# A change to a kernel

A Trainium2 kernel in raw Bass. Each change is traced through the code before it is run; then its result is given, and at the end why.

## The inputs

From the reference program:

~~~python
D_MODEL = 1024
BATCH = 1
SEQ = 512
DEPTH = 1
HEAD_DIM = 64
FOX_HEADS = 8
NSA_HEADS = 8
NSA_KV_HEADS = 2
CMP_BLOCK = 32
CMP_STRIDE = 16
CMP_HIDDEN = 256
SLC_BLOCK = 64
SLC_TOPK = 16
WINDOW = 512
Q_BLOCK = 128
N_GROUPS = 4
EXPERTS_PER_GROUP = 4
N_EXPERTS = N_GROUPS * EXPERTS_PER_GROUP
TOP_K_IN_GROUP = 2
D_EXPERT = 512
RMS_EPS = 1e-6
NEG_INF = -1e30
FORCE_SCORE = 1e4
FOX_W = FOX_HEADS * HEAD_DIM
NSA_W = NSA_HEADS * HEAD_DIM
NSA_KV_W = NSA_KV_HEADS * HEAD_DIM
IN_COLS = (FOX_W, FOX_W, FOX_W, FOX_HEADS,
           NSA_W, NSA_KV_W, NSA_KV_W, NSA_KV_W, NSA_KV_W, NSA_KV_W, NSA_KV_W, 3 * NSA_HEADS,
           D_MODEL, D_MODEL)
D_IN = sum(IN_COLS)
GRID_W = 64
EPS = 1e-6
NEG_INF_2 = -1e30
NA_HEADS = 8
NA_HEAD_DIM = 64
NA_WIN_H = 8
NA_WIN_W = 16
NA_QBLOCK_W = 16
NA_BAND_W = NA_QBLOCK_W + NA_WIN_W
NA_WIDTH = NA_HEADS * NA_HEAD_DIM
MLA_HEADS = 8
MLA_QK_NOPE = 64
MLA_QK_ROPE = 32
MLA_V_DIM = 64
MLA_Q_LORA = 256
MLA_KV_LORA = 128
MLA_QBLOCK = 128
def setup_inputs(seed=0):
    out = dict(first_inputs(seed))
    for name, value in second_inputs(seed + 1).items():
        if name != "x":
            out[name + "_2"] = value
    return out
def setup_inputs(seed=0):
    import zlib
    import numpy as np
    out = dict(_drawn_inputs(seed))
    spreads = {}
    factors = {'fox_q_g': 8.0,
     'fox_k_g': 4.316,
     'nsa_q_g': 8.0,
     'nsa_k_g': 7.517,
     'cmp_k_pos': 2.889,
     'b_group': 2.86,
     'b_router': 8.0,
     'mla_q_norm_g_2': 2.893,
     'ffn2_post_g_2': 3.368}
    for name, (base, spread) in spreads.items():
        noise = np.random.default_rng([zlib.crc32(name.encode()), seed]).standard_normal(out[name].shape)
        drawn = base * np.exp(spread * noise) if base else spread * noise
        out[name] = __import__('jax').numpy.asarray(drawn.astype(out[name].dtype))
    for name, factor in factors.items():
        out[name] = (out[name] * factor).astype(out[name].dtype)
    return out
~~~

## The kernel

This version passes the check below. Parts that the changes do not touch are left out, as marked.

~~~python
import numpy as np
P = 128
T, D = 512, 1024
NT = T // P
KD = D // P
H, DH = 8, 64
NE, NG, EPG, FE = 16, 4, 4, 512
NSLOT_BLOCKS = (2 * T + NE * (P - 1)) // P
F = 2816
NF = F // P
NCMP = 31
NEG = -1e30
RING = 3
SLOT = 4096
LAG = 3
CONSTS = {}
# ... lines 17 to 23 left out
def shape_constants():
# ... lines 25 to 47 left out
    for c0, band in ((0, 0), (16, 8), (48, 32)):
        col = c0 + np.arange(16)
# ... lines 50 to 56 left out
def weight_blocks(w):
    def chunks(m, c0, c1, cols):
        return m[c0 * P:c1 * P, cols].rearrange("(c p) n -> p c n", p=P)
    blocks = {}
    w_in, w_in2 = w["w_in"][0], w["w_in_2"][0]
    first = []
    for lo in (0, 512, 1024, 1544, 2056):
# ... lines 64 to 67 left out
    for lo in (2848, 3360):
        first.append([(0, 512, chunks(w_in, 0, 8, slice(lo, lo + 512)))])
    first.append([(0, 1024, chunks(w["w_fox_up"][0], 0, 4, slice(0, 1024)))])
    for lo in (3872, 4384):
        first.append([(0, 512, chunks(w_in, 0, 8, slice(lo, lo + 512)))])
    first.append([(0, 1024, chunks(w["w_nsa_up"][0], 0, 4, slice(0, 1024)))])
    for lo in (0, 512):
# ... lines 75 to 77 left out
    for lo, hi in ((0, 512), (512, 1024), (1024, 1536), (1536, 1952)):
        mid.append([(0, hi - lo, chunks(w_in2, 0, 8, slice(lo, hi)))])
    mid.append([(0, 768, chunks(w["mla_w_uq_2"][0], 0, 2, slice(0, 768))),
                (1536, 1024, chunks(w["mla_w_ukv_2"][0], 0, 1, slice(0, 1024)))])
# ... lines 82 to 101 stand in the diff
        return nc.alloc_sbuf_tensor(name, shape, dt)
# ... lines 103 to 111 stand in the diff
    rstd = sb("rstd", [P, 32])
    small = sb("small", [P, 1000])
    isml = sb("isml", [P, 64], i32)
    sums = sb("sums", [P, 8])
    nmax = sb("nmax", [P, 8])
    rr = sb("rr", [P, 8])
# ... lines 118 to 124 stand in the diff
        ap = arena[:, at:at + n]
        if len(shape) == 2:
            ap = ap.rearrange("p (a b) -> p a b", a=shape[0])
        if len(shape) == 3:
            ap = ap.rearrange("p (a b c) -> p a b c", a=shape[0], b=shape[1])
        return ap
    def c_(name):
        at, width = CONSTS[name]
# ... lines 133 to 147 left out
    PT = hn[:, :, :].rearrange("p (u a) b -> p u (a b)", u=2).rearrange("p u (j q) -> p u j q", j=4)
# ... lines 149 to 160 left out
    pos_raw = hn[0:32, 0, 0:P]
    gate_sig = carve(0, NT, D)
    mixtmp = carve(4096, 2, 512)
    Xb, XT = carve(0, D), carve(1024, KD, P)
    sg, hb, HTs, Yb = carve(2048, 512), carve(2560, 512), carve(3072, 4, P), carve(3584, D)
# ... lines 166 to 173 stand in the diff
    z3 = carve(13312, NT, 416)
    PB2 = carve(14976, 4, T)
    tab2 = carve(17024, 2, 768)
    sq_na = carve(18560, 4, T)
    rpbs = carve(20608, 64)
# ... lines 179 to 184 left out
    ps = [psum[:, i, :] for i in range(8)]
    Xs = nc.dram_tensor("x_slots", (24 * P, D), f32, kind="Internal").ap()
    Ys = nc.dram_tensor("y_slots", (NSLOT_BLOCKS * P, D), f32, kind="Internal").ap()
    Rp = nc.dram_tensor("rpb_padded", (H * 15, 64), f32, kind="Internal").ap()
    names = """x_in const_in moe_load0 moe_load1 moe_load2 y_stored load0 load1 load2 load3 gain_in0 gain_in1 gain_used head_gain_in pos_in misc_in cn_gain_in
        route_in hn_ready ht_psum ht_ready var_ready root_ready dve_step act_step pool_step
        sumsq z_psum z_evac sq_done sq_used head_ready tr_psum tr_evac k2_ready pos_psum pos_evac cmp_psum
        pos_bias_ready gelu_done cmp2_psum kcn_ready kcn_psum kct_ready
        fox_u fox_l lf_ready gate_raw gates_ready cum_psum cum_ready
# ... lines 194 to 200 stand in the diff
    loaded = [s[f"load{i}"] for i in range(RING)]
    blocks = weight_blocks(w)
    def place(n):
        return n % RING, n // RING
    def released(n, i=0):
        if n < 6:
            return s["z_psum"], 4 * n + 4
        if n < 8:
# ... lines 209 to 221 stand in the diff
        return (s["mla_psum"], 16) if k == 4 else (s["o2_psum"], 8 * (k - 4))
    def arrived(pe, n, i=0):
        slot, use = place(n)
        pe.wait_ge(loaded[slot], 32 * (use + 1) + 32 * i)
# ... lines 226 to 231 stand in the diff
    def half(ap, h):
        return ap[64 * (h % 2):64 * (h % 2) + 64]
    def make_phase(name):
        units, steps, groups, pairs = [], [], [], []
        if name == "first":
# ... lines 237 to 239 left out
        for g, (kind, h) in enumerate(heads):
            groups.append(dict(kind=kind, h=h, first=len(steps)))
            branches = {"fox": ("fox",), "nsa": ("slc", "win", "cmp"), "na": ("na",), "mla": ("mla",)}[kind]
            for br in branches:
                u = len(units)
                unit = dict(pair=g // 2, pv=[], last_of_pair=(br == branches[-1] and h % 2 == 1))
# ... lines 246 to 248 left out
                if kind in ("fox", "nsa") and br != "cmp":
# ... lines 250 to 255 left out
                    for i in range(NT):
                        n = P * (i + 1)
                        steps.append(dict(
# ... lines 259 to 262 left out
                            blocks=[(P * j, P) for j in range(i + 1)], rows=P, dst=P * i))
                    for j in range(NT):
                        unit["pv"].append((v_of(j), (j, P * j, T), (P * j, T), first_br and j == 0, last_br and j == NT - 1))
                elif br == "cmp":
                    for i in range(NT):
                        steps.append(dict(
                            u=u, g=g, lhsT=half(nqT, h)[:, h // 2, P * i:P * i + P], rhs=half(kcT, h)[:, kv, :],
                            keys=NCMP, mask=False, tab=None, const_tab=None, shift=512 + NCMP * i, first=i == 0,
                            last=i == NT - 1, gate=gates[:, 24 * i + 3 * h:24 * i + 3 * h + 1],
                            blocks=[(0, NCMP)], rows=NCMP, dst=P * i))
                    unit["pv"].append((vcmp[:, 64 * kv:64 * kv + 64], (0, 0, T), (0, T), False, True))
                elif kind == "na":
                    q_of = half(qT2, h)[:, h // 2, :]
                    k_of = half(kT2, h)[:, h // 2, :].rearrange("p (r c) -> p r c", r=8)
                    for b in range(4):
                        band = (0, 8, 24, 32)[b]
                        steps.append(dict(
                            u=u, g=g, lhsT=q_of[:, P * b:P * b + P], rhs=k_of[:, :, band:band + 32], keys=256,
                            mask=False, tab=None, const_tab=None, shift=256 * (0, 1, 1, 2)[b], first=b == 0,
                            last=b == 3, gate=None, blocks=[(0, P), (P, P)], rows=P, dst=P * b))
# ... lines 283 to 293 left out
        for unit in units:
            unit["h"] = 0
        at = 0
# ... lines 297 to 305 left out
        ph.update(n0=n_steps, u0=n_units, p0=n_pairs)
# ... lines 307 to 356 left out
    def attend_dve(dve, ph, evac, tables=None):
# ... lines 358 to 366 left out
        for m in range(len(steps) + LAG + 1):
            if m < len(steps):
# ... lines 369 to 379 left out
                nc.vector.tensor_tensor_reduce(
                    out=ph["pb"][:, (n0 + m) % 4, 0:n], in0=ps[(n0 + m) % 3][:, 0:n], in1=bias_of(ph, st), scale=-1.0,
                    scalar=3e38, op0=ALU.add, op1=ALU.min, accum_out=nmax[:, k:k + 1]).then_inc(s["scored"], 1)
# ... lines 383 to 387 left out
    def attend_act(act, ph, evac=None, tables=None):
# ... lines 389 to 391 left out
        for m in range(len(steps) + LAG + 1):
# ... lines 393 to 403 left out
            if 0 <= m - LAG < len(steps):
# ... lines 405 to 410 left out
                nj, rows = len(st["blocks"]), st["rows"]
                src = ps[3 + (n0 + n) % 2][0:rows, 0:P * nj].rearrange("p (j q) -> p j q", j=nj)
# ... lines 413 to 432 left out
    first, na, mla = phases
    def free_tab(eng, ph, g):
        if g >= 2:
            eng.wait_ge(s["scored"], ph["n0"] + ph["groups"][g - 1]["first"])
    def counter():
        return [0]
    def last_block(eng):
        return eng.value_load(isml[0:1, 32:33], min_val=2 * T // P - 1, max_val=NSLOT_BLOCKS - 1)
    block = nc.Block()
    with block, nc.allow_non_contiguous_dma(reason="gains of heads and outputs, a column each"):
        @block.sync
        def _(sp):
            def load(n, pieces, wait=None, sem_of=loaded):
                slot = place(n)[0]
                landed = sem_of[slot] if sem_of is loaded else moe_loaded[(n - AT_MOE) % RING]
                if n >= RING:
                    sem, value = wait or released(n - RING)
                    sp.wait_ge(sem, value)
                if len(pieces) == 1:
                    at, width, src = pieces[0]
                    k = src.shape[1] // 2
                    pieces = [(at, width, src[:, 0:k, :]), (at + k * width, width, src[:, k:, :])]
                for at, width, src in pieces:
                    k, cols = src.shape[1], src.shape[2]
                    if width == 288 and cols == 8:
                        dst = ring[:, slot, 0:k * width].rearrange("p (c n) -> p c n", c=k)[:, :, at:at + cols]
# ... lines 459 to 468 stand in the diff
            for n, pieces in enumerate(blocks["first"]):
                load(n, pieces)
            def expert(b):
                return sp.value_load(isml[0:1, ds(8 + b, 1)] if not isinstance(b, int) else isml[0:1, 8 + b:9 + b],
                                     min_val=0, max_val=NE - 1)
            def expert_weights(k, name, e, wait):
                load(AT_MOE + k, [(0, 512 if name != "w_down" else 1024,
                                   w[name][0][ds(e, 1), :, :].rearrange("o (c p) f -> p (o c) f", p=P))],
                     wait=wait, sem_of=moe_loaded)
            sp.wait_ge(s["routed"], 1)
            last = last_block(sp)
# ... lines 480 to 485 left out
            expert_weights(4, "w_down", e0, (s["gu_psum"], 2))
            with sp.Fori(2, last + 1) as b:
                e = expert(b)
                expert_weights(5, "w_gate", e, (s["gu_psum"], 2 * b - 1))
                expert_weights(6, "w_up", e, (s["gu_psum"], 2 * b))
# ... lines 491 to 511 stand in the diff
            sp.wait_ge(s["out_dma"], 16 * NT)
        @block.gpsimd
        def _(pool):
# ... lines 515 to 548 left out
            for g, last in enumerate((4, 8, 16, 24)):
                pool.wait_ge(s["z_evac"], last)
# ... lines 551 to 578 left out
            for k in range(2):
                for t in range(NT):
                    pool.indirect_dma_start(Xs[:, :], bass.IndirectOffsetOnAxis(ap=isml[:, 4 * k + t:4 * k + t + 1], axis=0),
                                            hn[:, t, :], None).then_inc(s["scattered"], 16)
# ... lines 583 to 586 left out
            last = last_block(pool)
            with pool.Fori(1, last + 1) as b:
                pool.wait_ge(s["xtr_psum"], 2 * b + 2)
                pool.dma_start(Xb, Xs[ds(P * b + P, P), :]).then_inc(s["x_slot"], 16)
                pool.wait_ge(s["yb_ready"], b)
                pool.dma_start(Ys[ds(P * b - P, P), :], Yb).then_inc(s["y_out"], 16)
            pool.wait_ge(s["yb_ready"], last + 1)
            pool.dma_start(Ys[ds(P * last, P), :], Yb).then_inc(s["y_out"], 16)
            pool.wait_ge(s["y_stored"], 1)
            for t in range(NT):
                for k in range(2):
                    n = 2 * t + k
                    if n >= 4:
                        pool.wait_ge(s["res_ready" if k else "y_used"], (4 if k else 0) + t - 1)
                    pool.indirect_dma_start(Yg[:, n % 4, :], None, Ys[:, :], bass.IndirectOffsetOnAxis(
# ... lines 602 to 608 stand in the diff
            pool.wait_ge(s["rpb_in"], 16)
            pool.dma_start(Rp, rpbs[0:120, :]).then_inc(s["rpb_out"], 16)
            pool.wait_ge(s["rpb_out"], 16)
            for h in range(H):
                for r in range(8):
                    src = bass.AP(tensor=Rp.tensor, offset=Rp.offset + 64 * (15 * h + r), ap=[[1, 16], [64, 8], [1, 48]])
# ... lines 615 to 628 left out
        def _(pe):
# ... lines 630 to 642 left out
            pe.wait_ge(s["ht_ready"], 8)
            def project(n, sem, cols, job):
                arrived(pe, n)
                wv = slot_view(n, 8, cols)
# ... lines 647 to 717 left out
            pe.wait_ge(s["pt_ready"], len(first["steps"]))
# ... lines 719 to 736 left out
            pe.wait_ge(s["ht_ready"], 16)
# ... lines 738 to 744 left out
            pe.wait_ge(s["ht_ready"], 24)
# ... lines 746 to 765 left out
            def gate_up(k, i=0):
                for g in range(2):
                    moe_arrived(pe, k + g, i)
                    wv = slot_view(AT_MOE + k + g, 8, 512)
                    for c in range(KD):
                        mm = nc.tensor.matmul(ps[g], XT[:, c, :], wv[:, c, :], start=c == 0, stop=c == KD - 1)
                    mm.then_inc(s["gu_psum"], 1)
# ... lines 773 to 777 left out
            def down(k, i=0):
                moe_arrived(pe, k, i)
                wv = slot_view(AT_MOE + k, 4, 1024)
                for hf in range(2):
                    for c in range(4):
                        mm = nc.tensor.matmul(ps[4 + hf], HTs[:, c, :], wv[:, c, 512 * hf:512 * hf + 512], start=c == 0, stop=c == 3)
                    mm.then_inc(s["y_psum"], 1)
# ... lines 785 to 790 left out
            def gate_up_and_down(b):
# ... lines 792 to 795 left out
                if not (isinstance(b, int) and b == 1):
                    pe.wait_ge(s["yb_ready"], b - 1)
# ... lines 798 to 800 left out
            last = last_block(pe)
            with pe.Fori(2, last + 1) as b:
                gate_up_and_down(b)
            pe.wait_ge(s["hts_ready"], last + 1)
            pe.wait_ge(s["yb_ready"], last)
# ... lines 806 to 848 stand in the diff
                n = AT_MID + q // 4
                if q % 4 == 0:
                    arrived(pe, n)
                cols = 512 if q < 12 else 416
                wv = slot_view(n, 8, cols)
# ... lines 854 to 874 left out
            def norm_sums(k, sq_):
# ... lines 876 to 880 left out
                mm.then_inc(s["nrm_psum"], 1)
# ... lines 882 to 908 left out
            for j in range(16):
                src, h = (qz, j) if j < 8 else (kf, j - 8)
# ... lines 911 to 922 left out
            for hf in range(2):
                arrived(pe, AT_MID + 5 + hf)
                wv = slot_view(AT_MID + 5 + hf, 8, 512)
                for t in range(NT):
                    for k in range(2):
# ... lines 928 to 942 stand in the diff
            def chained(ins):
                steps_done[0] += 1
# ... lines 945 to 950 left out
            def norm_squares(k):
                for t in range(NT):
                    if k == 0:
                        act.wait_ge(s["x_in"], 16 * NT)
                    else:
                        act.wait_ge(s["res_ready"], 4 * (k - 1) + t + 1)
# ... lines 957 to 971 stand in the diff
            act.wait_ge(s["pos_evac"], 1)
            norm_squares(0)
            to_hT(0)
            def z_copy(blk, dst, cols):
                for t in range(NT):
                    j = 4 * blk + t
                    act.wait_ge(s["z_psum"], j + 1)
                    nc.scalar.activation(dst[:, t, :], ps[j % 4][:, 0:cols], ACT.Copy).then_inc(s["z_evac"], 1)
# ... lines 980 to 1003 left out
            def fox_table(g):
# ... lines 1005 to 1008 left out
                nc.scalar.activation(tab[:, g % 2, 0:T], ps[7], ACT.Copy).then_inc(s["fox_tab"], 1)
            attend_act(act, first, tables=fox_table)
            for stage in range(2):
                for q in range(8):
                    hf, t = divmod(q, 4)
# ... lines 1014 to 1023 left out
            def slot_copy(b):
                for h_ in range(2):
                    act.wait_ge(s["xtr_psum"], 2 * b + (h_ + 1))
                    nc.scalar.activation(XT[:, 4 * h_:4 * h_ + 4, :], ps[2 + h_].rearrange("p (c q) -> p c q", c=4),
                                         ACT.Copy).then_inc(s["xt_ready"], 1)
            def expert_block(b):
                act.wait_ge(s["gu_psum"], 2 * b + 1)
                if not (isinstance(b, int) and b == 0):
                    act.wait_ge(s["hb_ready"], b)
                nc.scalar.activation(sg, ps[0], ACT.Silu).then_inc(s["silu_done"], 1)
                slot_copy(b + 1)
                act.wait_ge(s["htr_psum"], b + 1)
                nc.scalar.activation(HTs, ps[6].rearrange("p (c q) -> p c q", c=4), ACT.Copy).then_inc(s["hts_ready"], 1)
# ... lines 1037 to 1063 stand in the diff
                act.wait_ge(s["z2_psum"], q + 1)
                r = q % 4
                dst = (qT2, kT2, v2, z3)[q // 4][:, r, :]
                src = ps[q % 8][:, 0:dst.shape[1]]
                if q < 4:
                    dst = dst.rearrange("p (b r c) -> p r b c", b=4, r=8)
                    src = src.rearrange("p (r b c) -> p r b c", r=8, b=4)
                nc.scalar.activation(dst, src, ACT.Copy, scale=0.125 if q < 4 else 1.0)\
                    .then_inc(s["z2_evac"], 1)
            def squares(ph, dst):
                def evac(u):
                    unit = ph["units"][u]
# ... lines 1076 to 1086 left out
            for c in range(3):
                act.wait_ge(s["cn_psum"], c + 1)
                nc.scalar.activation(cT[:, c, :], ps[c], ACT.Copy).then_inc(s["ct_ready"], 1)
            for t in range(NT):
                for q in range(4):
# ... lines 1092 to 1095 left out
                    else:
# ... lines 1097 to 1100 left out
                        nc.scalar.activation(vm[:, t, :].rearrange("p (h n) -> p h n", h=H)[:, h:h + 4, :],
                                             kv[:, :, 64:128], ACT.Copy).then_inc(s["mla_evac"], 1)
            for j in range(0, 16, 2):
                act.wait_ge(s["mt_psum"], j + 1)
                dst = qTm if j < 8 else kTm
# ... lines 1106 to 1115 stand in the diff
            V = nc.vector
            def chained(ins):
# ... lines 1118 to 1142 left out
            def post_norm(factor):
                row_rstd()
                k = gains_used[0]
                dve.wait_ge(s[f"gain_in{k % 2}"], 16 * (k // 2 + 1))
                for t in range(NT):
                    chained(V.scalar_tensor_tensor(out=hn[:, t, :], in0=hn[:, t, :], scalar=rstd[:, t:t + 1],
                                                   in1=gain[:, k % 2, :], op0=ALU.mult, op1=ALU.mult))
                    V.scalar_tensor_tensor(out=xres[:, t, :], in0=hn[:, t, :], scalar=factor, in1=xres[:, t, :],
                                           op0=ALU.mult, op1=ALU.add).then_inc(s["res_ready"], 1)
                gains_used[0] += 1
                V.memset(nmax[:, 0:1], 0.0).then_inc(s["gain_used"], 1)
# ... lines 1154 to 1158 left out
            def head_norm(g):
                n = 32 if g < 3 else 16
                src = sq if g < 3 else sq[:, :, 0:256]
# ... lines 1162 to 1303 left out
            V.tensor_tensor(rt[:, 0:64], M[0], M[1], ALU.add).then_inc(s["chosen"], 1)
            gd = rt[:, 1024:1040].rearrange("p (t n) -> p t n", t=R)
            chained(V.tensor_tensor(gd, logits[:, :, 0:4], bc(top_g, 4), ALU.subtract))
            V.tensor_tensor(rt[:, 1040:1044], top2, top1, ALU.subtract).then_inc(s["exp_in"], 1)
# ... lines 1308 to 1344 left out
            def hidden(b):
                dve.wait_ge(s["silu_done"], b + 1)
                dve.wait_ge(s["gu_psum"], 2 * b + 2)
                V.tensor_tensor(hb, ps[1], sg, ALU.mult).then_inc(s["hb_ready"], 1)
            def y_copy(b):
                dve.wait_ge(s["y_psum"], 2 * b + 2)
                if not (isinstance(b, int) and b == 0):
                    dve.wait_ge(s["y_out"], 16 * b)
                V.tensor_copy(Yb, psum[:, 4:6, :].rearrange("p a b -> p (a b)")).then_inc(s["yb_ready"], 1)
# ... lines 1354 to 1356 left out
            last = last_block(dve)
# ... lines 1358 to 1361 left out
            dve.wait_ge(s["y_out"], 16 * last + 16)
            V.tensor_copy(Yb[0:1, 0:1], psum[0:1, 4, 0:1]).then_inc(s["y_stored"], 1)
            for t in range(NT):
                for k in range(2):
                    n = 2 * t + k
                    dve.wait_ge(s[f"y_back{n % 4}"], 16 * (n // 4 + 1))
                    if k:
                        dve.wait_ge(s["y_used"], t + 1)
# ... lines 1370 to 1389 stand in the diff
            zsq = carve(20672, 256)
            for t in range(NT):
                for k, (a, b_) in enumerate(((0, 256), (256, 384))):
                    ins = V.tensor_tensor_reduce(out=zsq[:, 0:b_ - a], in0=z3[:, t, a:b_], in1=z3[:, t, a:b_], scale=1.0,
                                                 scalar=0.0, op0=ALU.mult, op1=ALU.add, accum_out=ss[:, 16 + 4 * k + t:17 + 4 * k + t])
# ... lines 1395 to 1403 left out
            def na_table(g):
# ... lines 1405 to 1408 left out
                src = ps[7][:, 0:384].rearrange("p (j u) -> p j u", j=8)
# ... lines 1410 to 1415 left out
            dve.wait_ge(s["nrm_psum"], 1)
# ... lines 1417 to 1446 left out
            for j in range(1, 16, 2):
                dve.wait_ge(s["mt_psum"], j + 1)
                dst = qTm if j < 8 else kTm
                V.tensor_copy(dst[0:96, j % 8, :], ps[j % 3][0:96]).then_inc(s["mt_dve"], 1)
            dve.wait_ge(s["mla_tab"], 1)
            attend_dve(dve, mla, copy_out(mla, hT[:, 4:8, :], 988))
            dve.wait_ge(s["nrm_psum"], 2)
            variance(rstd[:, 28:32], ps[7][:, 4:8], 512).then_inc(s["var_ready"], 1)
            inverse_root(rstd[:, 28:32])
            for q in range(8):
                hf, t = divmod(q, 4)
                f_ = hn[:, t, 512 * hf:512 * hf + 512]
                dve.wait_ge(s["o2_psum"], 2 * q + 1)
                chained(V.tensor_scalar(f_, ps[(2 * q) % 6], rstd[:, 24 + t:25 + t], None, ALU.mult))
                dve.wait_ge(s["o2_psum"], 2 * q + 2)
# ... lines 1462 to 1470 stand in the diff
        "ffn1_post_g_2", "mix_pre_g_2", "w_in_2", "na_rpb_2", "mla_q_norm_g_2", "mla_w_uq_2", "mla_kv_norm_g_2",
        "mla_w_ukv_2", "na_out_norm_g_2", "mla_out_norm_g_2", "w_out_2", "mix_post_g_2", "ffn2_pre_g_2",
# ... lines 1473 to 1490 left out
~~~

## The check

Each version is built for the chip and then run in the instruction-level simulator with its race detector on. The run must end, and the outputs must be finite and agree with the reference within bounds. A version can fail by a data race, a semaphore race, a deadlock, NaN or inf, wrong values, a read of memory that it has not written, or a refusal by the build. The simulator fills memory that was never written with NaN and refuses most reads of bytes that still belong to an earlier tile.

## Change 1, to the kernel above

~~~diff
--- before.py
+++ after.py
@@ -82,20 +82,16 @@
     for lo in (0, 512):
         mid.append([(0, 512, chunks(w["w_out_2"][0], 0, 8, slice(lo, lo + 512)))])
     blocks["mid"] = mid
-    for n in ("1", "2"):
-        blocks["down" + n] = [[(0, 512, chunks(w[f"ffn{n}_w_down_2"][0], c0, c1, slice(half, half + 512)))]
-                              for half in (0, 512) for c0, c1 in DOWN_SPLIT]
     return blocks
-DOWN_SPLIT = ((0, 8), (8, 16), (16, NF))
-N_FIRST, N_MID, N_GU, N_DOWN = 16, 7, NF // 2, 6
-AT_MOE = N_FIRST
-AT_FFN1 = AT_MOE
-AT_MID = AT_FFN1 + N_GU + N_DOWN
-AT_FFN2 = AT_MID + N_MID
+N_FIRST = 16
+AT_MOE = AT_MID = N_FIRST
+HALF = NF // 2
+UNITS = HALF + (HALF + 1) // 2
+RAW = 4
 def build_blocks(nc, w, out):
     import concourse.bass as bass
     from concourse import mybir
-    f32, i32 = mybir.dt.float32, mybir.dt.int32
+    f32, i32, f32r = mybir.dt.float32, mybir.dt.int32, mybir.dt.float32r
     ALU, ACT, AX = mybir.AluOpType, mybir.ActivationFunctionType, mybir.AxisListType
     ds = bass.ds
     def sb(name, shape, dt=f32):
@@ -103,9 +99,7 @@
     def view(ap, dims, off=0):
         return bass.AP(tensor=ap.tensor, offset=ap.offset + off, ap=[ap.ap[0]] + dims)
     const = sb("const", [P, NCONST])
-    ring = sb("ring", [P, RING, SLOT])
     xres = sb("xres", [P, NT, D])
-    hT = sb("hT", [P, KD, T])
     hn = sb("hn", [P, NT, D])
     gain = sb("gain", [P, 2, D])
     ss = sb("ss", [P, 32])
@@ -118,7 +112,14 @@
     cmp_w2 = sb("cmp_w2", [P, 2, 2, DH])
     w_route = sb("w_route", [P, KD, 20])
     AR = 21880
-    arena = sb("arena", [P, AR])
+    slab_at = (nc.sbuf_base + 31) // 32 * 32
+    slab = sb("slab", [P, RING * SLOT + KD * T + AR])
+    ring = slab[:, 0:RING * SLOT].rearrange("p (s n) -> p s n", s=RING)
+    hT = slab[:, RING * SLOT:RING * SLOT + KD * T].rearrange("p (k t) -> p k t", k=KD)
+    ARENA = RING * SLOT + KD * T
+    arena = slab[:, ARENA:]
+    def parts(name, at, *shape):
+        return nc.alloc_sbuf_tensor_at(name, [P] + list(shape), f32r, offset=slab_at + 4 * at)
     def carve(at, *shape):
         n = int(np.prod(shape))
         assert at + n <= AR, (at, shape)
@@ -166,8 +167,11 @@
     Yg = carve(4608, 4, D)
     rt = carve(8704, 2048)
     zeros = cmp_w2[:, :, :, :].rearrange("p a b c -> p (a b c)")
-    hid = carve(0, NF, T)
-    sgb = carve(NF * T, 2, T)
+    w_hi, w_lo = parts("w_hi", 0, 2, 2048), parts("w_lo", SLOT, 2, 2048)
+    hT_hi, hT_lo = parts("hT_hi", 2 * SLOT, KD, T), parts("hT_lo", 3 * SLOT, KD, T)
+    hid_hi, hid_lo = parts("hid_hi", ARENA, HALF, T), parts("hid_lo", ARENA + HALF * T, HALF, T)
+    sgb = carve(2 * HALF * T, 2, T)
+    raw = carve(AR - RAW * 2048, RAW, 2048)
     qT2, kT2, Vband = carve(0, 4, T), carve(2048, 4, T), carve(4096, 4, 1024)
     v2 = carve(8192, NT, 512)
     xrev = carve(10240, H, 384)
@@ -194,7 +198,7 @@
         tab_psum fox_tab nsa_tab na_tab mla_tab score_psum scored expd recd scaled pt_psum pt_ready pv_psum o_evac o_sq
         mix_psum mix_sig mixed res_ready route_psum chosen exp_in exp_out routed zero_ready zero_out scattered x_slot xtr_psum xt_ready
         gu_psum silu_done hb_ready htr_psum hts_ready y_psum yb_ready y_out y_back0 y_back1 y_back2 y_back3 y_used
-        ff_psum ff_silu ff_hid fd_block fd_psum f_evac
+        raw0 raw1 raw2 raw3 split_hi split_lo unit_done ff_silu gated hid_high ff_hid fd_psum f_evac hT_low_ready
         z2_psum z2_evac rpb_in rpb_pad rpb_out rpb_zero xrev_in band_in cn_ready cn_psum ct_ready
         mla_psum mla_evac roped mt_psum mt_act mt_dve nrm_psum o2_psum out_dma vm_free""".split()
     s = {n: nc.alloc_semaphore(n) for n in names}
@@ -209,13 +213,6 @@
             return s["cmp_psum"], 2 * (n - 5)
         if n < N_FIRST:
             return s["mix_psum"], (4, 8, 16, 20, 24, 32, 36, 40)[n - 8]
-        for f, at in ((0, AT_FFN1), (1, AT_FFN2)):
-            k = n - at
-            if 0 <= k < N_GU:
-                return s["ff_psum"], NF * f + 2 * k + 2
-            if N_GU <= k < N_GU + N_DOWN:
-                half, part = divmod(k - N_GU, 3)
-                return (s["fd_block"], 4 * f + 2 * half + part + 1) if part < 2 else (s["fd_psum"], 8 * f + 4 * half + 4)
         k = n - AT_MID
         if k < 4:
             return s["z2_psum"], 4 * k + 4
@@ -226,6 +223,29 @@
     moe_loaded = [s[f"moe_load{i}"] for i in range(RING)]
     def moe_arrived(pe, k, i=0):
         pe.wait_ge(moe_loaded[k % RING], 32 * (k // RING + 1) + 32 * i)
+    raw_in = [s[f"raw{i}"] for i in range(RAW)]
+    def unit_used(eng, g, v, i=0):
+        if v == UNITS - 1:
+            eng.wait_ge(s["fd_psum"], 8 * g + 8)
+        else:
+            eng.wait_ge(s["unit_done"], i + ((UNITS - 1) * g + v + 1))
+    def split_high(g, v, i=0):
+        act, u = nc.scalar, UNITS * g + v
+        act.wait_ge(raw_in[u % RAW], 32 * (u // RAW + 1) + (i * 8))
+        if v >= 2:
+            unit_used(act, g, v - 2, i)
+        elif g % 2:
+            unit_used(act, g - 1, UNITS + v - 2)
+        act.activation(w_hi[:, u % 2, :], raw[:, u % RAW, :], ACT.Copy).then_inc(s["split_hi"], 1)
+    def split_low(g, v, i=0):
+        dve, u = nc.vector, UNITS * g + v
+        dve.wait_ge(s["split_hi"], i + (u + 1))
+        dve.tensor_tensor(w_lo[:, u % 2, :], raw[:, u % RAW, :], w_hi[:, u % 2, :].bitcast(f32), ALU.subtract)\
+            .then_inc(s["split_lo"], 1)
+    def products(out, high, low, by_high, by_low, first, last):
+        nc.tensor.matmul(out, high, by_high, start=first, stop=False)
+        nc.tensor.matmul(out, high, by_low, start=False, stop=False)
+        return nc.tensor.matmul(out, low, by_high, start=False, stop=last)
     def slot_view(n, chunks, width, at=0):
         slot = place(n)[0]
         return ring[:, slot, at:at + chunks * width].rearrange("p (c n) -> p c n", c=chunks)
@@ -459,10 +479,6 @@
                     else:
                         dst = ring[:, slot, at:at + k * width].rearrange("p (c n) -> p c n", c=k)[:, :, 0:cols]
                     sp.dma_start(dst, src).then_inc(landed, 16)
-            def load_gu(n, name, b, wait=None):
-                gu = w[name][0]
-                load(n, [(2048 * g, 256, gu[:, ds(b * 256 + g * F, 256)].rearrange("(c p) n -> p c n", p=P))
-                         for g in range(2)], wait=wait)
             for t in range(NT):
                 sp.dma_start(xres[:, t, :], w["x"][0, t * P:(t + 1) * P, :]).then_inc(s["x_in"], 16)
             sp.dma_start(const[:, :], w["consts"]).then_inc(s["const_in"], 16)
@@ -491,21 +507,34 @@
                 before = expert(b - 1)
                 expert_weights(7, "w_down", before, (s["y_psum"], 2 * b - 2))
             expert_weights(5, "w_down", expert(last), (s["gu_psum"], 2 * last + 1))
-            def ffn(f, at, name):
-                for b in range(3):
-                    load_gu(at + b, name + "_w_gu_2", b,
-                            ((s["gu_psum"], 2 * last + 2), (s["y_psum"], 2 * last), (s["y_psum"], 2 * last + 2))[b] if f == 0 else None)
+            def ffn_half(g, name):
+                gu, down, first_chunk = w[name + "_w_gu_2"][0], w[name + "_w_down_2"][0], HALF * (g % 2)
+                def unit(v, sources, i=0, number=None):
+                    u = UNITS * g + v
+                    if u >= RAW:
+                        sp.wait_ge(s["split_lo"], i + (u + 1 - RAW))
+                    for at, src in sources:
+                        k, cols = src.shape[1], src.shape[2]
+                        sp.dma_start(raw[:, u % RAW, at:at + k * cols].rearrange("p (c n) -> p c n", c=k), src)\
+                            .then_inc(raw_in[u % RAW], 16)
+                def gate_up_unit(v, i=0):
+                    unit(v, [(1024 * k, gu[:, ds(i * P + ((first_chunk + v) * P + k * F), P)].rearrange("(c p) n -> p c n", p=P))
+                             for k in range(2)], i)
+                for v in range(3):
+                    gate_up_unit(v)
                 with sp.Fori(0, 2) as i:
-                    for q in range(3):
-                        load_gu(at + 3 + q, name + "_w_gu_2", 3 * i + (3 + q), (s["ff_psum"], 6 * i + (NF * f + 2 * q + 2)))
-                for b in (9, 10):
-                    load_gu(at + b, name + "_w_gu_2", b)
-                for k, pieces in enumerate(blocks["down" + name[-1]]):
-                    load(at + N_GU + k, pieces)
-            ffn(0, AT_FFN1, "ffn1")
+                    for q in range(4):
+                        gate_up_unit(3 + q, 4 * i)
+                for j in range(0, HALF, 2):
+                    rows = down[(first_chunk + j) * P:(first_chunk + min(j + 2, HALF)) * P, :].rearrange("(c p) n -> p c n", p=P)
+                    unit(HALF + j // 2, [(512 * rows.shape[1] * k, rows[:, :, 512 * k:512 * k + 512]) for k in range(2)])
+            ffn_half(0, "ffn1")
+            ffn_half(1, "ffn1")
             for k, pieces in enumerate(blocks["mid"]):
-                load(AT_MID + k, pieces)
-            ffn(1, AT_FFN2, "ffn2")
+                load(AT_MID + k, pieces, wait=(s["fd_psum"], 16) if k < RING else None)
+            sp.wait_ge(s["nrm_psum"], 2)
+            ffn_half(2, "ffn2")
+            ffn_half(3, "ffn2")
             for t in range(NT):
                 sp.wait_ge(s["res_ready"], 4 * 4 + t + 1)
                 sp.dma_start(out[0, t * P:(t + 1) * P, :], xres[:, t, :]).then_inc(s["out_dma"], 16)
@@ -602,7 +631,7 @@
                         ap=isml[:, 4 * k + t:4 * k + t + 1], axis=0)).then_inc(s[f"y_back{n % 4}"], 16)
             for k in range(2, 5):
                 load_gain(k)
-            pool.wait_ge(s["fd_psum"], 8)
+            pool.wait_ge(s["fd_psum"], 16)
             nc.gpsimd.memset(rpbs[0:120, :], 0.0).then_inc(s["rpb_zero"], 1)
             pool.wait_ge(s["rpb_zero"], 1)
             pool.dma_start(rpbs[0:120, 16:47], w["na_rpb_2"][0].rearrange("h a b -> (h a) b")).then_inc(s["rpb_in"], 16)
@@ -806,43 +835,56 @@
             down(2, last)
             pe.wait_ge(s["yb_ready"], last + 1)
             pe.wait_ge(s["xt_ready"], 2 * last + 4)
-            def ffn(f, at):
-                def chunk_pair(n, j, k, i=0):
-                    arrived(pe, n, i)
-                    wv = ring[:, place(n)[0], :].rearrange("p (g c n) -> p g c n", g=2, c=8)
-                    for q in range(2):
-                        if k + q >= 3:
-                            pe.wait_ge(s["ff_hid"], j + (NF * f + q - 2))
-                        for g in range(2):
-                            for c in range(KD):
-                                mm = nc.tensor.matmul(ps[2 * ((k + q) % 3) + g], wv[:, g, c, P * q:P * q + P], hT[:, c, :],
-                                                      start=c == 0, stop=c == KD - 1)
-                        mm.then_inc(s["ff_psum"], 1)
-                chunk_pair(at, 0, 0)
-                chunk_pair(at + 1, 2, 2)
-                with pe.Fori(0, 3) as i:
-                    for q in range(3):
-                        chunk_pair(at + 2 + q, 6 * i + (4 + 2 * q), 4 + 2 * q, i)
-                for hf in range(2):
-                    for part, (c0, c1) in enumerate(DOWN_SPLIT):
-                        n = at + N_GU + 3 * hf + part
-                        arrived(pe, n)
-                        if part == 0 and hf == 0:
-                            pe.wait_ge(s["ff_hid"], NF * f + NF)
-                        wv = slot_view(n, c1 - c0, 512)
-                        for t in range(NT):
-                            for c in range(c0, c1):
-                                mm = nc.tensor.matmul(ps[4 * hf + t], hid[:, c, P * t:P * t + P], wv[:, c - c0, :],
-                                                      start=c == 0, stop=c == NF - 1)
-                            if part == 2:
-                                mm.then_inc(s["fd_psum"], 1)
-                            elif t == NT - 1:
-                                mm.then_inc(s["fd_block"], 1)
-                if f == 0:
-                    pe.wait_ge(s["f_evac"], 8)
+            def ffn_half(g):
+                base = HALF * g
+                evac = 24 * (g // 2) + 8 * (g % 2)
+                def gate_up_unit(v, i=0):
+                    u = UNITS * g + v
+                    pe.wait_ge(s["split_lo"], i + (u + 1))
+                    if v >= 2:
+                        pe.wait_ge(s["ff_hid"], i + (base + v - 1))
+                    elif g % 2:
+                        pe.wait_ge(s["f_evac"], evac - 8 + 2 * v + 2)
+                    for k in range(2):
+                        for c in range(KD):
+                            col = 1024 * k + P * c
+                            mm = products(ps[2 * (v % 2) + k], w_hi[:, u % 2, col:col + P], w_lo[:, u % 2, col:col + P],
+                                          hT_hi[:, c, :], hT_lo[:, c, :], c == 0, c == KD - 1)
+                    mm.then_inc(s["unit_done"], 1)
+                for v in range(3):
+                    gate_up_unit(v)
+                with pe.Fori(0, 2) as i:
+                    for q in range(4):
+                        gate_up_unit(3 + q, 4 * i)
+                for j in range(0, HALF, 2):
+                    v = HALF + j // 2
+                    u = UNITS * g + v
+                    n = min(2, HALF - j)
+                    pe.wait_ge(s["split_lo"], u + 1)
+                    if j == 0 and g % 2:
+                        pe.wait_ge(s["f_evac"], evac)
+                    if j > 0:
+                        pe.wait_ge(s["ff_hid"], base + HALF)
+                    else:
+                        pe.wait_ge(s["ff_hid"], base + HALF - 1)
+                    for m in (4, 5, 6, 7, 0, 1, 2, 3) if j == 0 else range(8):
+                        t, hf = divmod(m, 2)
+                        if j == 0 and m == 0:
+                            pe.wait_ge(s["ff_hid"], base + HALF)
+                        for c in range(j, j + n):
+                            col = 512 * (n * hf + c - j)
+                            mm = products(ps[m], hid_hi[:, c, P * t:P * t + P], hid_lo[:, c, P * t:P * t + P],
+                                          w_hi[:, u % 2, col:col + 512], w_lo[:, u % 2, col:col + 512],
+                                          c == 0, c == HALF - 1)
+                        if j + n == HALF:
+                            mm.then_inc(s["fd_psum"], 1)
+                    if j + n < HALF:
+                        mm.then_inc(s["unit_done"], 1)
             to_features(3)
-            pe.wait_ge(s["ht_ready"], 32)
-            ffn(0, AT_FFN1)
+            pe.wait_ge(s["hT_low_ready"], 8)
+            ffn_half(0)
+            ffn_half(1)
+            pe.wait_ge(s["f_evac"], 16)
             to_features(4)
             pe.wait_ge(s["ht_ready"], 40)
             for q in range(16):
@@ -928,15 +970,16 @@
                         j = 8 * hf + 2 * t + k
                         bank = j % 6
                         if j >= 6:
-                            pe.wait_ge(s["f_evac"], 8 + (j - 6) // 2 + 1)
+                            pe.wait_ge(s["f_evac"], 16 + (j - 6) // 2 + 1)
                         for c in range(4):
                             mm = nc.tensor.matmul(ps[bank], hT[:, 4 * k + c, P * t:P * t + P], wv[:, 4 * k + c, :],
                                                   start=c == 0, stop=c == 3)
                         mm.then_inc(s["o2_psum"], 1)
-            pe.wait_ge(s["f_evac"], 16)
+            pe.wait_ge(s["f_evac"], 24)
             to_features(5)
-            pe.wait_ge(s["ht_ready"], 48)
-            ffn(1, AT_FFN2)
+            pe.wait_ge(s["hT_low_ready"], 16)
+            ffn_half(2)
+            ffn_half(3)
         @block.scalar
         def _(act):
             steps_done, roots = counter(), counter()
@@ -957,15 +1000,15 @@
                     nc.scalar.activation(hn[:, t, :], xres[:, t, :], ACT.Square, accum_out=ss[:, t:t + 1])\
                         .then_inc(s["sumsq"], 1)
                 root(rstd[:, 0:NT])
-            def to_hT(k):
+            def to_hT(k, dst=hT):
                 for m in range(8):
                     act.wait_ge(s["ht_psum"], 8 * k + m + 1)
                     t, h_ = divmod(m, 2)
-                    nc.scalar.activation(hT[:, 4 * h_:4 * h_ + 4, P * t:P * t + P],
+                    nc.scalar.activation(dst[:, 4 * h_:4 * h_ + 4, P * t:P * t + P],
                                          ps[m].rearrange("p (c q) -> p c q", c=4), ACT.Copy).then_inc(s["ht_ready"], 1)
-            def post_squares(base):
+            def post_squares(evacuated):
                 for t in range(NT):
-                    act.wait_ge(s["f_evac"], base + 4 + t + 1)
+                    act.wait_ge(s["f_evac"], evacuated(t))
                     nc.scalar.activation(arena[:, t * D:t * D + D], hn[:, t, :], ACT.Square, accum_out=ss[:, t:t + 1])\
                         .then_inc(s["sumsq"], 1)
                 root(rstd[:, 0:NT])
@@ -1037,27 +1080,42 @@
             act.wait_ge(s["routed"], 1)
             slot_copy(0)
             expert_block(0)
-            with act.Fori(1, last_block(act) + 1) as b:
+            last = last_block(act)
+            with act.Fori(1, last + 1) as b:
                 expert_block(b)
+            act.wait_ge(s["yb_ready"], last + 1)
+            split_high(0, 0)
             norm_squares(2)
-            to_hT(3)
-            def ffn(f):
-                def chunk(j, k):
-                    act.wait_ge(s["ff_psum"], j + (NF * f + 1))
-                    if k >= 2:
-                        act.wait_ge(s["ff_hid"], j + (NF * f - 1))
-                    nc.scalar.activation(sgb[:, k % 2, :], ps[2 * (k % 3)], ACT.Silu).then_inc(s["ff_silu"], 1)
-                for j in range(4):
-                    chunk(j, j)
-                with act.Fori(0, 3) as i:
-                    for q in range(6):
-                        chunk(6 * i + (4 + q), 4 + q)
-                for m in range(8):
-                    hf, t = divmod(m, 4)
-                    act.wait_ge(s["fd_psum"], 8 * f + m + 1)
-                    nc.scalar.activation(hn[:, t, 512 * hf:512 * hf + 512], ps[m], ACT.Copy).then_inc(s["f_evac"], 1)
-                post_squares(16 * f)
-            ffn(0)
+            split_high(0, 1)
+            to_hT(3, hT_hi)
+            def ffn_half(g):
+                base = HALF * g
+                def chunk(v, i=0):
+                    act.wait_ge(s["unit_done"], i + ((UNITS - 1) * g + v + 1))
+                    if v >= 2:
+                        act.wait_ge(s["ff_hid"], i + (base + v - 1))
+                    nc.scalar.activation(sgb[:, v % 2, :], ps[2 * (v % 2)], ACT.Silu).then_inc(s["ff_silu"], 1)
+                    split_high(g, v + 2, i)
+                    act.wait_ge(s["gated"], i + (base + v + 1))
+                    at = hid_hi[:, v, :] if isinstance(i, int) else hid_hi[:, ds(i + v, 1), :].rearrange("p a q -> p (a q)")
+                    nc.scalar.activation(at, sgb[:, v % 2, :], ACT.Copy).then_inc(s["hid_high"], 1)
+                for v in range(3):
+                    chunk(v)
+                with act.Fori(0, 2) as i:
+                    for q in range(4):
+                        chunk(3 + q, 4 * i)
+                for v in range(HALF + 2, UNITS):
+                    split_high(g, v)
+                if g % 2 == 0:
+                    split_high(g + 1, 0)
+                    for m in range(8):
+                        t, hf = divmod(m, 2)
+                        act.wait_ge(s["fd_psum"], 8 * g + m + 1)
+                        nc.scalar.activation(hn[:, t, 512 * hf:512 * hf + 512], ps[m], ACT.Copy).then_inc(s["f_evac"], 1)
+                    split_high(g + 1, 1)
+            ffn_half(0)
+            ffn_half(1)
+            post_squares(lambda t: 8 + 2 * t + 2)
             norm_squares(3)
             to_hT(4)
             for q in range(16):
@@ -1106,10 +1164,14 @@
                 nc.scalar.activation(dst[0:96, j % 8, :], ps[j % 3][0:96], ACT.Copy).then_inc(s["mt_act"], 1)
             attend_act(act, mla, squares(mla, sq_mla))
             root(rstd[:, 28:32])
-            post_squares(8)
+            post_squares(lambda t: 16 + 4 + t + 1)
+            split_high(2, 0)
             norm_squares(4)
-            to_hT(5)
-            ffn(1)
+            split_high(2, 1)
+            to_hT(5, hT_hi)
+            ffn_half(2)
+            ffn_half(3)
+            post_squares(lambda t: 32 + 2 * t + 2)
         @block.vector
         def _(dve):
             steps_done, roots, gains_used, norms = counter(), counter(), counter(), counter()
@@ -1370,20 +1432,47 @@
                     V.scalar_tensor_tensor(out=xres[:, t, :], in0=Yg[:, n % 4, :], scalar=wts[:, 4 * k + t:4 * k + t + 1],
                                            in1=xres[:, t, :], op0=ALU.mult, op1=ALU.add)\
                         .then_inc(s["res_ready" if k else "y_used"], 1)
+            split_low(0, 0)
             norm_rows()
             free_gain(16)
-            def ffn(f, gain_at):
-                def chunk(j, k):
-                    dve.wait_ge(s["ff_silu"], j + (NF * f + 1))
-                    V.tensor_tensor(hid[:, j, :] if isinstance(j, int) else hid[:, ds(j, 1), :].rearrange("p a q -> p (a q)"),
-                                    ps[2 * (k % 3) + 1], sgb[:, k % 2, :], ALU.mult).then_inc(s["ff_hid"], 1)
-                for j in range(4):
-                    chunk(j, j)
-                with dve.Fori(0, 3) as i:
-                    for q in range(6):
-                        chunk(6 * i + (4 + q), 4 + q)
-                post_norm(0.5)
-            ffn(0, 3)
+            split_low(0, 1)
+            def low_features(k):
+                for m in range(8):
+                    t, h_ = divmod(m, 2)
+                    part = slice(4 * h_, 4 * h_ + 4), slice(P * t, P * t + P)
+                    dve.wait_ge(s["ht_ready"], 8 * k + m + 1)
+                    V.tensor_tensor(hT_lo[:, part[0], part[1]], ps[m].rearrange("p (c q) -> p c q", c=4),
+                                    hT_hi[:, part[0], part[1]].bitcast(f32), ALU.subtract).then_inc(s["hT_low_ready"], 1)
+            low_features(3)
+            def ffn_half(g):
+                base = HALF * g
+                def chunk(v, i=0):
+                    dve.wait_ge(s["ff_silu"], i + (base + v + 1))
+                    V.tensor_tensor(sgb[:, v % 2, :], ps[2 * (v % 2) + 1], sgb[:, v % 2, :], ALU.mult).then_inc(s["gated"], 1)
+                    split_low(g, v + 2, i)
+                    dve.wait_ge(s["hid_high"], i + (base + v + 1))
+                    lo, hi = (a[:, v, :] if isinstance(i, int) else a[:, ds(i + v, 1), :].rearrange("p a q -> p (a q)")
+                              for a in (hid_lo, hid_hi))
+                    V.tensor_tensor(lo, sgb[:, v % 2, :], hi.bitcast(f32), ALU.subtract).then_inc(s["ff_hid"], 1)
+                for v in range(3):
+                    chunk(v)
+                with dve.Fori(0, 2) as i:
+                    for q in range(4):
+                        chunk(3 + q, 4 * i)
+                for v in range(HALF + 2, UNITS):
+                    split_low(g, v)
+                if g % 2 == 0:
+                    split_low(g + 1, 0)
+                    split_low(g + 1, 1)
+                else:
+                    for m in range(8):
+                        t, hf = divmod(m, 2)
+                        part = hn[:, t, 512 * hf:512 * hf + 512]
+                        dve.wait_ge(s["fd_psum"], 8 * g + m + 1)
+                        V.tensor_tensor(part, ps[m], part, ALU.add).then_inc(s["f_evac"], 1)
+            ffn_half(0)
+            ffn_half(1)
+            post_norm(0.5)
             norm_rows()
             free_gain(20)
             dve.wait_ge(s["z2_evac"], 16)
@@ -1462,9 +1551,14 @@
                 V.scalar_tensor_tensor(out=f_, in0=ps[(2 * q + 1) % 6], scalar=rstd[:, 28 + t:29 + t], in1=f_,
                                        op0=ALU.mult, op1=ALU.add).then_inc(s["f_evac"], 1)
             post_norm(1.0)
+            split_low(2, 0)
             norm_rows()
             free_gain(24)
-            ffn(1, 7)
+            split_low(2, 1)
+            low_features(5)
+            ffn_half(2)
+            ffn_half(3)
+            post_norm(0.5)
 _INS = ["x", "norm_mix_g", "w_in", "b_forget", "fox_q_g", "fox_k_g", "nsa_q_g", "nsa_k_g", "cmp_k_w1", "cmp_k_w2",
         "cmp_k_pos", "cmp_v_w1", "cmp_v_w2", "cmp_v_pos", "w_fox_up", "w_nsa_up", "w_out", "norm_ffn_g", "w_group",
         "b_group", "w_router", "b_router", "w_gate", "w_up", "w_down", "ffn1_pre_g_2", "ffn1_w_gu_2", "ffn1_w_down_2",
~~~

### Trace

1. The hunks, in the diff's order.
- `weight_blocks` and constants: the "down" blocks go. HALF = 11, UNITS = 11 + 6 = 17, RAW = 4, AT_MID = 16.
- Allocation: `slab` replaces ring, hT and arena. `parts` puts f32r names on the same bytes.
- Carves: `w_hi`/`w_lo` on ring slots 0 and 1, `hT_hi` on slot 2, `hT_lo` on hT, `hid_hi`/`hid_lo` on arena 0..11264, `sgb` 11264..12288, `raw` 13688..21880 as 4 slots of 2048.
- Semaphores: ff_psum and fd_block go; raw0-3, split_hi, split_lo, unit_done, gated, hid_high and hT_low_ready come.
- `released` loses its FFN cases. New helpers: `unit_used`, `split_high`, `split_low`, `products`.
- SP: `load_gu` goes. `ffn_half(g, name)` loads raw units; the mid loads wait for fd_psum 16; ffn2 waits for nrm_psum 2.
- Pool: the rpbs wait becomes fd_psum 16.
- PE: `ffn_half(g)`, banks 0-3 for gate/up, 0-7 for down; f_evac constants 16 and 24.
- ACT and DVE: splits, gating, hid high and low, evacuation, shifted f_evac waits.

2. Space. 3 × 4096 + 4096 + 21880 = 38264 elements, the sum of the three old tensors, so no growth. Raw ends at 13688 + 8192 = 21880 = AR, and sgb ends at 12288, below raw. Closed.

3. Mid loads on the ring. n = 16 gives slot 1, use 5. Slot 1 held n = 1, 4, 7, 10, 13, which is 160, so `arrived` asks for 192: right. `wait=(s["fd_psum"], 16)` covers all three overwritten slots, since PE waited for split_lo and hT_low_ready before its last product.

4. PE gate/up banks. Unit v uses banks 2(v%2) and the next one. v = 2 waits for ff_hid ≥ base + 1, the end of chunk 0. Loop trip i = 1, q = 3 is v = 10 and waits for 4 + base + 5 = base + 9, the end of chunk 8, which used the same banks. For g = 1, v = 0 needs f_evac ≥ 2 and v = 1 needs ≥ 4, the banks ACT emptied. Right.

5. Down banks. At j = 0, m = 4..7 come first under ff_hid ≥ base + 10. At m = 0 the wait is base + 11, so banks 0-3 of chunks 9 and 10 are free. For odd g, f_evac ≥ 8 or 32 frees banks 4-7. unit_done rises 11 + 5 = 16 per half, matching `(UNITS - 1) * g`. fd_psum rises by 8.

6. Does ACT overwrite hid in `post_squares` while PE still reads it? It starts for t = 0 at f_evac 10, when only m = 0, 1 of the last unit are certain. It writes arena 0..4096. The last unit has j = 10 and reads only c = 10: hid_hi at 5120..5632, hid_lo above that. The Trainium skill has matmuls start and complete in program order, so reads of c < 8 are over. Closed.

7. Do the splits block each other? ACT chunk v: silu, split_high(v + 2) needing unit_done of v, then a wait for `gated`. DVE raises gated before split_low(v + 2), then waits for hid_high. No cycle. split_high 13..16 wait for units 11..14, whose split_lo values DVE has given by then. At g + 1, v = 0, unit 15 of the old half is asked for through unit_done, and v = 1 asks for fd_psum 8g + 8. Slots agree: u = 17 is slot 1 like unit 15, u = 18 is slot 0 like 16. Closed.

8. The raw ring on SP. The consumer waits `32 * (u // RAW + 1) + (i * 8)`; with i passed as 4·i a trip adds 32, one use of a slot. Units 7..10 thus take slots 3, 0, 1, 2 with the second or third use. The producer has:
`if u >= RAW:` / `sp.wait_ge(s["split_lo"], i + (u + 1 - RAW))`.
Here u = UNITS·g + v is the Python number of trip 0; the runtime i is only in the wait value. For g = 0 the peeled units are u = 0, 1, 2. In `with sp.Fori(0, 2) as i`, q = 0 calls gate_up_unit(3, 4·i), so u = 3.

9. Is the missing wait for u = 3 harmless on both trips? The body is emitted once. At q = 0, 3 ≥ 4 is false, so no wait is emitted. Trip 0 loads unit 3 into raw slot 3: first use, right.
- q = 1: u = 4, waits for split_lo ≥ 1.
- q = 2: u = 5, ≥ 2.
- q = 3: u = 6, ≥ 3.

Trip 1, q = 0 is real unit 7, again slot 3. It should wait for split_lo ≥ 4, and waits for nothing. The last wait SP passed is split_lo ≥ 3, which covers units 0, 1 and 2 only.

10. Can anything else order unit 7's write behind unit 3's readers? split_lo 3 is raised by DVE in chunk 0, after ACT's split_high(0, 2). Unit 3 is split in chunk 1: ACT waits for unit_done 2, does the silu, then reads raw slot 3; DVE subtracts after that. DVE's subtract comes after split_lo 3 on the same engine, split_lo 3 does not wait for ACT's read, and SP waits for neither. SP issues unit 6's DMAs and then at once unit 7's two DMAs into raw[:, 3, :]. Nothing orders them against ACT's read, DVE's read, or unit 3's own DMA writes, since SP waits neither for split_lo ≥ 4 nor on raw3. The Trainium skill (DMA page) says two DMAs on one queue are not ordered and that the completion semaphore is the only ordering.

11. Does the back edge of `Fori` repair it? The printed lines put no wait there, and the passing code guarded its SP loop loads with explicit waits. A loop edge on SP would not wait for ACT and DVE in any case, since they run their own streams. The other halves escape: g = 1 has u = 20, so the wait is emitted. The fault lies in g = 0, second trip, one unit.

12. Secondary effect: raw3 then takes increments from units 3 and 7 with no consumer wait between, so ACT's wait for 32 may be met beside unit 7's increments. That is a semaphore hazard on the same missing wait, but the increments land with the data, after the write has begun. Unit 3's DMA was issued much earlier, so its 32 normally stands already. If the overwrite wins, hidden chunk 3 uses chunk 7's weights, giving wrong values downstream.

13. Remaining places. ffn2 raw loads wait for nrm_psum 2; u = 34 asks for split_lo ≥ 31, already met. The sums PE reads follow MLA attention; some MLA carves are left out. hT_low_ready 8 and 16 match two calls of `low_features`. f_evac runs 8, 16, 24, 32, 40 and every printed constant fits. Matmul operands in `products` are all f32r.

14. Weighing. Banks, counts and the split hand-off hold. One fault stands: the build-time test `u >= RAW` drops the guard for raw slot 3 on the second trip of the first half's loop. The unordered pair exists on every schedule. The forecast is a data race on `raw` slot 3, met before the semaphore effect or any wrong output.

Verdict before the run: it fails with a data race (chance of passing: 4 in 100).

### Result

The version failed with a data race.

~~~text
RaceCondition: Single-core race (core 0)
WRITE(slab) without proper synchronization with prior op WRITE(slab) that updates raw3 to 16, but this WRITE only waited on raw3 >= 0. Both are SDMA packets (numbered per (queue, engine) ring, over the whole run, in the order their producers registered them): prior is packets on HWDGE queue of SP (qSPDynamicHW) engines 0,1,2,3,4,5,6,7,8,9,10,11,12,13,14,15 (#139 on engine 0); current is packets on HWDGE queue of SP (qSPDynamicHW) engines 0,1,2,3,4,5,6,7,8,9,10,11,12,13,14,15 (#147 on engine 0): same ring (engine 0), but no packet from #139 up to (not including) #147 carries DMB or WB, and a bi [cut]
Prior Instruction I-286 :  SP DMACopy out=[dt.float32@slab_set+36216:[[38264, 128], [128, 8], [1, 128]], R64[SP_bcreg0_lo:SP_bcreg0_hi]] in=[dt.float32@in_ffn1_w_gu_2_set:R[SP_tmp_284][[5632, 128], [720896, 8], [1, 128]], R64[SP_bcreg0_lo:SP_bcreg0_hi]] queue=qSPDynamicHW mode=Copy oob_is_err=True cce_op=AluOpType.bypass single_packet=False ant_dge_precooked=True  update:S[raw3]+=16
Current Instruction I-286 :  SP DMACopy out=[dt.float32@slab_set+36216:[[38264, 128], [128, 8], [1, 128]], R64[SP_bcreg0_lo:SP_bcreg0_hi]] in=[dt.float32@in_ffn1_w_gu_2_set:R[SP_tmp_284][[5632, 128], [720896, 8], [1, 128]], R64[SP_bcreg0_lo:SP_bcreg0_hi]] queue=qSPDynamicHW mode=Copy oob_is_err=True cce_op=AluOpType.bypass single_packet=False ant_dge_precooked=True  update:S[raw3]+=16
~~~

## Trying a fix

Step 9 found this fault. I-286, both prior and current, is unit 3's DMA at q = 0: slab offset 36216 is 16384 + 13688 + 3 × 2048, raw slot 3, and `raw3 >= 0` reflects the guard missing for unit 7. The message's middle is cut.

~~~diff
--- before.py
+++ after.py
@@ -512,5 +512,5 @@
                 def unit(v, sources, i=0, number=None):
                     u = UNITS * g + v
-                    if u >= RAW:
+                    if u >= RAW - 1:
                         sp.wait_ge(s["split_lo"], i + (u + 1 - RAW))
                     for at, src in sources:
~~~

At g = 0, u = 3 occurs only inside the loop, so the body now waits for split_lo ≥ 4·i: 0 on trip 0 and 4 on trip 1, after both reads of unit 3. Units 0, 1 and 2 stay unguarded first uses. No count, space or cyclic wait is added, since unit 3 needs no later load. The remaining risk is a second fault behind the first, above all where raw meets left-out carves. Chance of passing: 82 in 100.

The patched version passed the check.

The passing run confirms the cause and finds no second fault behind it; the patched version was not run on a chip. The patch cures the fault. On trip 0 the wait is for 0 and holds nothing back; on trip 1 it is for 4, exactly unit 3's last read. Nothing is given up. The same test could instead read `if u >= RAW or not isinstance(i, int):`, which was not run.

## Why change 1 failed

The deciding rule is in the Trainium skill's DMA page: DMAs on one queue do not order their writes, and only a wait on a semaphore orders a later load behind the earlier one.

Before the change, `load` tested `if n >= RING:` with n of 16 or more for all FFN blocks, so the test held on all trips and the loop loads waited on `ff_psum`. The new numbering starts at 0.

A chip is open to harm as well: unit 7 can overwrite unit 3 before it is split (not run).

The trace in hindsight. Steps 8 to 10 decided it, and they hold. The run settles step 11's doubt, since the `Fori` edge did not order the two writes. Step 12's second effect, the mixing of increments from units 3 and 7, goes with the same wait: in the patched version unit 7 is issued only after ACT's wait for unit 3 has passed. Step 13's remark on MLA carves rests on left-out lines, as it says. The passing run supports the bank, f_evac and split closings.

To carry over. When a ring's reuse wait is guarded by a build-time test inside a runtime loop, evaluate the test with the first trip's number and ask whether a later trip of the same instruction reuses a slot without the wait.
